# A change to a kernel

A Trainium2 kernel in raw Bass. Each change is traced through the code before it is run; then its result is given, and at the end why.

## The inputs

From the reference program:

~~~python
D_MODEL = 1024
BATCH = 1
SEQ = 1024
DEPTH = 1
CHUNK = 64
Q_BLOCK = 128
GMLP_BLOCK = 128
A_GROUPS = 4
A_GDIM = 64
A_WIDTH = A_GROUPS * A_GDIM
B_HEADS = 4
B_QK_DIM = 64
B_V_DIM = 2 * B_QK_DIM
B_WIDTH = B_HEADS * B_V_DIM
C_HEADS = 4
C_HEAD_DIM = 64
C_WIDTH = C_HEADS * C_HEAD_DIM
IDX_HEADS = 8
IDX_DIM = 32
TOPK_MAX = 256
MIX_WIDTH = A_WIDTH + B_WIDTH + C_WIDTH
FFN_HIDDEN = -(-8 * D_MODEL // (3 * 256)) * 256
OFF_A_U = 0
OFF_A_V = OFF_A_U + A_WIDTH
OFF_B_Q = OFF_A_V + A_WIDTH
OFF_B_K = OFF_B_Q + B_HEADS * 2 * B_QK_DIM
OFF_B_V = OFF_B_K + B_HEADS * 2 * B_QK_DIM
OFF_C_Q = OFF_B_V + B_WIDTH
OFF_C_K = OFF_C_Q + C_WIDTH
OFF_C_V = OFF_C_K + C_WIDTH
OFF_I_Q = OFF_C_V + C_WIDTH
OFF_I_K = OFF_I_Q + IDX_HEADS * IDX_DIM
OFF_I_W = OFF_I_K + IDX_DIM
IN_WIDTH = OFF_I_W + IDX_HEADS
DEEPNORM_ALPHA = (2 * DEPTH) ** 0.25
DEEPNORM_BETA = (8 * DEPTH) ** -0.25
LN_EPS = 1e-5
A_HEADS = 8
A_HEAD_DIM = D_MODEL // 16
A_WIDTH_2 = A_HEADS * A_HEAD_DIM
def setup_inputs(seed=0):
    out = dict(first_inputs(seed))
    for name, value in second_inputs(seed + 1).items():
        if name != "x":
            out[name + "_2"] = value
    return out
def setup_inputs(seed=0):
    import zlib
    import numpy as np
    out = dict(_drawn_inputs(seed))
    spreads = {}
    factors = {'gmlp_b_s': 3.56,
     'gmlp_ln_g': 7.953,
     'gmlp_ln_b': 29.178,
     'lam_q1': 57.376,
     'lam_k2': 98.488,
     'diff_subln_g': 3.348,
     'ln2_b': 2.683,
     'g_mix_post_2': 3.891,
     'g_ff_pre_2': 3.719,
     'g_ff_post_2': 4.078,
     'b_f_2': 64.0,
     'pool_scale_2': 3.222,
     'lam_k1': 5.859}
    for name, (base, spread) in spreads.items():
        noise = np.random.default_rng([zlib.crc32(name.encode()), seed]).standard_normal(out[name].shape)
        drawn = base * np.exp(spread * noise) if base else spread * noise
        out[name] = jnp.asarray(drawn.astype(out[name].dtype))
    for name, factor in factors.items():
        out[name] = (out[name] * factor).astype(out[name].dtype)
    return out
~~~

## The kernel

This version passes the check below. Parts that the changes do not touch are left out, as marked.

~~~python
from contextlib import ExitStack
import concourse.bass as bass
from concourse import mybir
F32 = mybir.dt.float32
F32R = mybir.dt.float32r
I32 = mybir.dt.int32
BF16 = mybir.dt.bfloat16
ALU = mybir.AluOpType
ACT = mybir.ActivationFunctionType
AX = mybir.AxisListType
P = 128
S = 1024
D = 1024
NB = S // P
KT = D // P
# ... lines 16 to 19 left out
NEG = -8e30
ALPHA = 2.0 ** 0.25
EPS_LN = 1e-5
# ... lines 23 to 27 left out
SLOPES = [2.0 ** (-2.0 * (h + 1)) for h in range(4)]
POOL_WINDOWS = (2, 4, 8, 16)
A_U, B_Q, B_V, C_Q, C_V, I_Q, I_K, I_W = 0, 512, 1536, 2048, 2560, 2816, 3072, 3104
V2, FL2, Z2, GL2 = 1024, 1536, 1544, 2568
N_ADA = 6 * D // P
RING, PARTS = 4, 3
HALF_PARTS = 2 * PARTS
SCORE_UNITS = [(b, h) for b in range(2, NB) for h in range(8)]
HALVES = (0, 1)
# ... lines 37 to 41 left out
def whole(n, dmas=1):
# ... lines 43 to 48 stand in the diff
    order = [(plain, j) for j in range(n_plain)]
    order += [(turns, i) for i in range(4, NB)]
# ... lines 51 to 56 stand in the diff
    "turn_x": ([], [None] * 4),
    "cqk": (whole(2), [0, 1]),
    "cv": (whole(4, 2), [None, None, None, 3]),
    "auv": (whole(4), [None, None, None, 3]),
# ... lines 61 to 68 stand in the diff
    "out1": (split(8), [None, None, None, 7]),
# ... lines 70 to 88 left out
    "down2": (down_steps(FFT // 2), []),
# ... lines 90 to 96 stand in the diff
    ORDER += [("sum1", half)] + [("down1", half * FT + k) for k in range(FT)]
# ... lines 98 to 110 left out
class Ledger:
    def __init__(self):
# ... lines 113 to 116 left out
        slot_free, half_free = [None] * RING, [None] * HALF_PARTS
        n_loads = n_parts = n_units = n_halves = 0
        for stage, i in ORDER:
# ... lines 120 to 126 stand in the diff
                n_loads += 1
                if kind == "seven":
                    slot_free[s] = ("low", stage, 7 * i + (5, 7)[c])
# ... lines 130 to 139 left out
                if kind:
                    assert n_halves % 2 == 0
                    self.part_before[stage, i, c] = half_free[2 * q:2 * q + 2]
# ... lines 143 to 149 stand in the diff
                    self.halves[stage, 7 * i + m] = (r, half_free[r])
                    half_free[r] = ("product", stage, 7 * i + m + 1)
                    n_halves += 1
# ... lines 153 to 160 left out
    def slot(self, stage, i, c):
        return self.chunks[stage, i, c][0]
    def loaded(self, stage, i, c):
        return self.chunks[stage, i, c][1]
    def slot_uses(self, stage, i, c):
        return self.chunks[stage, i, c][2]
    def part(self, stage, i, c):
        return self.chunks[stage, i, c][3]
    def part_uses(self, stage, i, c):
        return self.chunks[stage, i, c][4]
# ... lines 171 to 174 left out
    def pair(self, stage, i, u):
        return self.units[stage, i, u][0]
    def pair_uses(self, stage, i, u):
        return self.units[stage, i, u][1]
    def full(self, stage, i, u):
# ... lines 180 to 182 left out
        s, _, uses, q, part_uses, _, is_split = self.chunks[stage, i, chunk]
        return ("parts_used", q, part_uses + 1) if is_split else ("weights_used", s, uses + 1)
def program(nc, t, out):
    L = Ledger()
    with ExitStack() as ctx:
        def sem(name):
            return ctx.enter_context(nc.semaphore(name))
        KB = 256
        END = 186 * KB
        arena = ctx.enter_context(nc.sbuf_tensor("arena", [P, END], F32))
        arena_base = nc.sbuf_base - END * 4
        def view(kb, *dims):
            n = 1
            for d in dims:
                n *= d
            a = arena[:, int(kb * KB):int(kb * KB) + n]
            names = "abcd"[:len(dims)]
            if len(dims) > 1:
                a = a.rearrange(f"p ({' '.join(names)}) -> p {' '.join(names)}",
                                **{x: d for x, d in zip(names[1:], dims[1:])})
            return a
        def rounded(name, kb, *dims):
            return nc.alloc_sbuf_tensor_at(name, [P, *dims], F32R, offset=arena_base + kb * 1024)
        def alias(name, kb, *dims):
# ... lines 207 to 213 stand in the diff
        bqkT = view(32, 8, S)
        mixT_high, mixT_low = rounded("mixT_high", 32, KT, S), rounded("mixT_low", 120, KT, S)
# ... lines 216 to 223 left out
        score = {b: arena[:, score_off[b]:score_off[b] + P * (b + 1)] for b in range(2, NB)}
        bv = view(97, NB, 512)
        cvw = view(113, NB, 264)
        iqT = view(121.5, 2, S)
# ... lines 228 to 234 stand in the diff
        probT = view(158, 2, NB, P)
# ... lines 236 to 242 stand in the diff
        w_high, w_low = w_parts[:, :, 0, :], w_parts[:, :, 1, :]
# ... lines 244 to 259 left out
        fl, lsf_a, lsf_b = view(16, S), view(20, S), view(24, S)
# ... lines 261 to 295 left out
        ring = small("ring", P, 4, 1024)
        ident = small("ident", P, P)
        causal8 = small("causal8", P, P)
        wsT = small("wsT", P, 4, P)
        pool_w = small("pool_w", P, 2, P)
        misc = small("misc", P, 440)
        at = [0]
# ... lines 303 to 312 left out
        enough, ties = cut(6), cut(6)
        trial, reject = cut(6).bitcast(I32), cut(6).bitcast(I32)
        lam_s, lam_e, neglam = cut(2), cut(2), cut(1)
# ... lines 316 to 318 left out
        o_ssq = cut(32)
# ... lines 320 to 322 left out
        vstat = view(163.25, 3, 32)
# ... lines 324 to 326 left out
        PS = ctx.enter_context(nc.psum_tensor("PS", [P, 8, 512], F32))
        def pair(p):
            return PS[:, 2 * p:2 * p + 2, :]
# ... lines 330 to 339 left out
        weights_used = [sem(f"weights_used{s}") for s in range(RING)]
        parts_used = [sem(f"parts_used{q}") for q in range(PARTS)]
        weights_high = sem("weights_high")
        psum_full = [sem(f"psum_full{p}") for p in range(4)]
        psum_free = [sem(f"psum_free{p}") for p in range(4)]
# ... lines 345 to 349 left out
        consts_loaded = sem("consts_loaded")
# ... lines 351 to 366 stand in the diff
        xres_loaded = sem("xres_loaded")
# ... lines 368 to 385 left out
        xhat_made = [sem("xhat_made"), sem("xhat2_made")]
# ... lines 387 to 396 stand in the diff
        x3_made, out_made, out_stored = sem("x3_made"), sem("out_made"), sem("out_stored")
        class Sevens:
            def __init__(self, stage, g0, t0, p0, s0, n, x_high, x_low, t_high, t_low, temps, sums):
# ... lines 400 to 415 left out
            def part(self, n):
                q, e = divmod(L.half(self.stage, n), 2)
                return w_high[:, q, 512 * e:512 * e + 512], w_low[:, q, 512 * e:512 * e + 512]
# ... lines 419 to 572 left out
        class DownSevens:
# ... lines 574 to 599 left out
            def part(self, n):
                q, e = divmod(L.half(self.stage, n), 2)
                return w_high[:, q, 512 * e:512 * e + 512], w_low[:, q, 512 * e:512 * e + 512]
# ... lines 603 to 654 left out
            def add_hidden(self, dve, n):
# ... lines 656 to 662 left out
                if p == 2:
                    ins = dve.tensor_tensor(s, s, raw, ALU.add)
                elif p == 3:
                    ins = dve.tensor_tensor(s, s, raw, ALU.subtract)
                else:
                    ins = dve.tensor_tensor(raw if p == 4 else s, raw, s, ALU.subtract)
# ... lines 669 to 683 left out
            def add_weights(self, dve, n):
# ... lines 685 to 690 left out
                if p == 5:
                    ins = dve.tensor_tensor(raw, t, raw, ALU.subtract)
                elif p == 6:
                    ins = dve.tensor_tensor(t, t, raw, ALU.subtract)
                else:
                    ins = dve.tensor_tensor(t, raw, t, ALU.subtract)
# ... lines 697 to 793 left out
            def slot(self, u, m):
                return 2 * (u % 3) + m
# ... lines 796 to 964 left out
        def tok(b):
# ... lines 966 to 972 stand in the diff
# ... lines 973 to 997 left out
# ... lines 998 to 1005 stand in the diff
            g, half = divmod(u, 2)
            if u == 0:
                pe.wait_ge(pool_w_loaded, 64)
# ... lines 1009 to 1052 left out
        def weights_here(pe, stage, i, c):
            pe.wait_ge(weights_loaded[L.slot(stage, i, c)], L.loaded(stage, i, c))
        def split_here(pe, stage, i, c):
            pe.wait_ge(weights_used[L.slot(stage, i, c)], L.slot_uses(stage, i, c) + 1)
        def pair_here(pe, stage, i, u):
            if L.pair_uses(stage, i, u):
                pe.wait_ge(psum_free[L.pair(stage, i, u)], L.pair_uses(stage, i, u))
        def freed(eng, stage, i, u):
            eng.wait_ge(psum_free[L.pair(stage, i, u)], L.pair_uses(stage, i, u) + 1)
        def all_pairs_free(eng, stage, i=0):
# ... lines 1063 to 1065 left out
        def unit_here(eng, stage, i, u):
            kind, n, value = L.full(stage, i, u)
            eng.wait_ge({"weights_used": weights_used, "parts_used": parts_used, "psum_full": psum_full}[kind][n], value)
        def strip(of, b):
            return of[:, 2 * (b % 4):2 * (b % 4) + 2, 512 * (b // 4):512 * (b // 4) + 512]
        def half_of(h):
            return slice(512 * h, 512 * h + 512)
        def ada(pe, j):
# ... lines 1074 to 1084 left out
            mm.then_inc(weights_used[s], 1)
        def rows_out(act, g):
            last = 4 * g + 3
            act.wait_ge(weights_used[L.slot("ada", 0, last)], L.slot_uses("ada", 0, last) + 1)
            if g >= 1:
                act.wait_ge(ada_stored, 16 * g)
# ... lines 1091 to 1122 stand in the diff
                pair_here(pe, stage, 0, b)
                for k in range(tiles):
                    mm = pe.transpose(PS[:, 2 * p + k // 4, (k % 4) * P:(k % 4 + 1) * P], source(b, k), ident[:, :])
                mm.then_inc(psum_full[p], 1)
        def turn_tiles(pe, stage, i, source, apart=1):
# ... lines 1128 to 1134 left out
        def feature_tile(pe, stage, i, c, u, bank, h, x_high, x_low, tile_here=None, order=range(KT)):
# ... lines 1136 to 1146 left out
        def feature_tiles_split(pe, stage, i, h, x_high, x_low, tile_here=None):
# ... lines 1148 to 1155 left out
        def out_product(pe, stage, h, x_high, x_low, at, tile_here=None):
# ... lines 1157 to 1171 left out
        def _(pe):
# ... lines 1173 to 1220 left out
            for n, (b, h) in enumerate(SCORE_UNITS):
# ... lines 1222 to 1228 left out
                mm.then_inc(psum_full[p], 1)
                if n % 3 == 2:
                    for _ in range(1 if b < 5 else 2):
                        cqk_step(step)
# ... lines 1233 to 1248 stand in the diff
                p = L.pair("gmlp", 0, g // 2)
# ... lines 1250 to 1253 left out
                if g % 2 == 1:
                    mm.then_inc(psum_full[p], 1)
# ... lines 1256 to 1404 left out
        def _(act):
# ... lines 1406 to 1408 left out
            def link():
                act.wait_ge(act_chain, act_links[0])
            def copy_features(stage, i, dest, at=0):
                for c in range(len(STAGES[stage][0])):
                    p = L.pair(stage, i, c)
                    unit_here(act, stage, i, c)
                    act.copy(dest[:, at + c, :], flat(p)).then_inc(psum_free[p], 1)
            def copy_tiles(stage, h, u, dest):
                p = L.pair(stage, h, u)
                unit_here(act, stage, h, u)
                act.copy(dest[:, 2 * u:2 * u + 2, half_of(h)], pair(p)).then_inc(psum_free[p], 1)
# ... lines 1420 to 1466 left out
            def xhat_half(h):
                act.wait_ge(rms_rstd[0], h + 1)
                act.wait_ge(x2_stored, 16 * 4 * (h + 1))
                for b in range(4 * h, 4 * h + 4):
                    act.activation(y1[:, b, :], y1[:, b, :], ACT.Copy, scale=rstd[:, b:b + 1]).then_inc(xhat_made[0], 1)
            for b in range(NB):
                p = L.pair("turn_x", b // 4, b % 4)
                unit_here(act, "turn_x", b // 4, b % 4)
# ... lines 1475 to 1482 stand in the diff
                act.copy(iqT[:, c, :] if c < 2 else ikT[:, :], flat(p)).then_inc(psum_free[p], 1)
            for u in range(4):
                p = L.pair("cv", 0, u)
                unit_here(act, "cv", 0, u)
                act.copy(cvw[:, 2 * u:2 * u + 2, :], pair(p)[:, :, 0:264]).then_inc(psum_free[p], 1)
            def copy_cqk(i, c):
                p = L.pair("cqk", i, c)
                unit_here(act, "cqk", i, c)
                act.copy(cqkT[:, 2 * i + c, :], flat(p)).then_inc(psum_free[p], 1)
            for n, (b, h) in enumerate(SCORE_UNITS):
                p = L.pair("score", 0, n)
                unit_here(act, "score", 0, n)
                if n >= 2:
                    act.wait_ge(score_added, n - 1)
                act.activation(relu[:, n % 2, 0:P * (b + 1)], flat(p)[:, 0:P * (b + 1)], ACT.Relu
# ... lines 1498 to 1526 stand in the diff
            sparse.act(act)
# ... lines 1528 to 1705 left out
            for slot in range(2):
                act.wait_ge(hid_stored[slot], STORED2)
            for h in HALVES:
                for u in range(4):
                    copy_tiles("z2", h, u, z2T)
# ... lines 1711 to 1720 stand in the diff
            for r in (slice(0, 8), slice(64, 72)):
                act.copy(cum_r[r, :], fl[0:8, :]).then_inc(cum_high, 1)
# ... lines 1723 to 1725 left out
            def branch(i):
                act.wait_ge(merged_made, i + 1)
                act.copy(mergedT_high[:, i % KT, :], mergedT[:, i % KT, :]).then_inc(merged_high_made, 1)
# ... lines 1729 to 1892 left out
            for u in range(4):
# ... lines 1894 to 1899 left out
                act.activation(rstd[:, b:b + 1], rstd[:, b:b + 1], ACT.Sqrt, scale=1.0 / D).then_inc(rms_sqrt[3], 1)
        links = [0]
        @block.vector
        def _(dve):
            def link():
                links[0] += 1
                dve.wait_ge(dve_chain, links[0])
# ... lines 1907 to 1923 stand in the diff
                freed(dve, "cv", 0, u)
            do(dve.tensor_scalar(cvw[:, :, 256:264], cvw[:, :, 256:264], 1.0 / 16, None, ALU.mult))
            for n, (b, h) in enumerate(SCORE_UNITS):
# ... lines 1927 to 1929 left out
                if h == 0:
                    dve.tensor_scalar(score[b], relu[:, n % 2, 0:N], wcol, None, ALU.mult).then_inc(score_added, 1)
                else:
                    dve.wait_ge(score_added, n)
                    dve.scalar_tensor_tensor(out=score[b], in0=relu[:, n % 2, 0:N], scalar=wcol, in1=score[b],
                                             op0=ALU.mult, op1=ALU.add).then_inc(score_added, 1)
            dve.wait_ge(score_added, len(SCORE_UNITS))
            blocks = range(2, NB)
            for b in blocks:
                dve.memset(score[b][0:64, P * b + 64:P * b + P], FORBIDDEN).then_inc(topk_step, 1)
            steps = [len(blocks)]
            def stepped(ins):
# ... lines 1942 to 1955 stand in the diff
                count(g, ALU.is_ge, lambda n: 0.0)
            for bit in range(31, -1, -1):
# ... lines 1958 to 1963 stand in the diff
                    if bit == 31:
                        stepped(dve.tensor_scalar(trial[:, cols], reject[:, cols], 2 ** 30, None, ALU.bitwise_xor))
# ... lines 1966 to 1969 left out
# ... lines 1970 to 1975 stand in the diff
                rank = ranks[:, 0:N]
                T, left = guess(column[b]), ties[:, column[b]:column[b] + 1]
                stepped(dve.tensor_scalar(tested[b], score[b], T, None, ALU.is_equal))
                dve.wait_ge(topk_step, steps[0])
# ... lines 1980 to 1996 left out
            do(dve.tensor_scalar(vstat[:, 0, :], vstat[:, 0, :], 1.0 / 64, None, ALU.mult))
            do(dve.tensor_tensor(vg, vg, over(vstat[:, 0, :]), ALU.subtract))
# ... lines 1999 to 2006 stand in the diff
            dve.tensor_tensor(av, av, aln[:, 1:2, :].to_broadcast([P, NB, 256]), ALU.add).then_inc(v_normed, 1)
            for g in range(4):
# ... lines 2009 to 2012 left out
                ins = dve.scalar_tensor_tensor(out=ug, in0=PS[:, 2 * p + g % 2, :].rearrange("p (b c) -> p b c", c=64),
                                               scalar=bs_col[:, g:g + 1], in1=ug, op0=ALU.add, op1=ALU.mult)
# ... lines 2015 to 2022 stand in the diff
                for b in ((2 * u, 2 * u + 1) if u < 4 else ()):
                    do(dve.tensor_tensor(o_sq[:, 4 * (b % 4):4 * (b % 4) + 4, :], o_heads[b], o_heads[b], ALU.mult))
# ... lines 2025 to 2033 stand in the diff
# ... lines 2034 to 2284 left out
            for h in HALVES:
                p = L.pair("fl2", h, 0)
                unit_here(dve, "fl2", h, 0)
                dve.tensor_scalar(lsf_a[0:8, half_of(h)], PS[0:8, 2 * p, :], b_f[0:8, 0:1], None, ALU.add
                                  ).then_inc(psum_free[p], 1)
# ... lines 2290 to 2296 stand in the diff
            for g in range(2):
# ... lines 2298 to 2300 left out
                for tap in (1, 0):
                    back = 2 - tap
                    do(dve.scalar_tensor_tensor(out=y[:, back:S], in0=u[:, 0:S - back],
                                                scalar=conv_w[:, 2 * tap + g:2 * tap + g + 1], in1=y[:, back:S],
# ... lines 2305 to 2311 stand in the diff
            do(dve.tensor_tensor_scan(fl[0:8, :], lsf_b[0:8, :], lsf_a[0:8, :], 0.0, ALU.mult, ALU.add))
            dve.memset(cum_r[:, :].bitcast(F32), 0.0).then_inc(cum_done, 1)
# ... lines 2314 to 2479 left out
        def _(pool):
            def split_weight(stage, i, c):
                s, q = L.slot(stage, i, c), L.part(stage, i, c)
                pool.wait_ge(weights_loaded[s], L.loaded(stage, i, c))
                for before in L.part_before[stage, i, c]:
                    part_here(pool, before)
                pool.tensor_scalar(w_high[:, q, :], ring[:, s, :], 1.0, 1.0, ALU.mult, ALU.mult
                                   ).then_inc(weights_high, 1)
                pool.wait_ge(weights_high, L.splits_before(stage, i, c) + 1)
                pool.tensor_tensor(w_low[:, q, :], ring[:, s, :], w_high[:, q, :].bitcast(F32),
                                   ALU.subtract).then_inc(weights_used[s], 1)
# ... lines 2491 to 2500 left out
            def column(name, width=P):
                return t[name].rearrange("a (k p) -> p (a k)", p=width)
            links = [0]
            def do(ins):
                links[0] += 1
                ins.then_inc(pool_chain, 1)
                pool.wait_ge(pool_chain, links[0])
            do(pool.memset(ident[:, :], 0.0))
            pool.affine_select(out=ident[:, :], in_=ident[:, :], compare_op=ALU.not_equal, fill=1.0, base=0,
                               pattern=[[-1, P]], channel_multiplier=1).then_inc(ident_made, 1)
# ... lines 2511 to 2518 stand in the diff
            for dst, name in ((g_mix_pre, "g_mix_pre_2"), (g_ff_pre, "g_ff_pre_2"), (g_mix_post, "g_mix_post_2"),
# ... lines 2520 to 2529 left out
            assert loads == N_CONSTS
# ... lines 2531 to 2542 stand in the diff
                split_weight("out1", 0, k)
# ... lines 2544 to 2546 left out
            for g in range(2):
                pool.iota(pool_inv[:, g, :], pattern=[[1, 16]], base=1, channel_multiplier=0,
                          allow_small_or_imprecise_dtypes=True).then_inc(counts_made, 1)
# ... lines 2550 to 2597 left out
        def _(sp):
# ... lines 2599 to 2609 left out
            def feature_tile_load(stage, i, c, w, column):
                slot_free(stage, i, c)
                load(stage, i, c, ring[:, L.slot(stage, i, c), :].rearrange("p (k n) -> p k n", k=KT),
                     w.rearrange("(k p) n -> p k n", p=P)[:, :, column:column + P])
            def two_tile_load(stage, i, c, w, at):
                slot_free(stage, i, c)
                load(stage, i, c, ring[:, L.slot(stage, i, c), :].rearrange("p (k n) -> p k n", k=2),
                     w.rearrange("(k p) n -> p k n", p=P)[:, 2 * c:2 * c + 2, at:at + 512])
# ... lines 2618 to 2637 left out
            for i in range(2):
                for c in range(2):
# ... lines 2640 to 2650 stand in the diff
                for k in range(KT):
                    row_tile_load("out1", h, k, t["w_out"][0], k)
# ... lines 2653 to 2658 left out
            def hidden1(n):
                h, k = divmod(n, FT)
                at = h * PLAIN1 + k // 2 if k < 2 * PLAIN1 else k
# ... lines 2662 to 2748 left out
~~~

## The check

Each version is built for the chip and then run in the instruction-level simulator with its race detector on. The run must end, and the outputs must be finite and agree with the reference within bounds. A version can fail by a data race, a semaphore race, a deadlock, NaN or inf, wrong values, a read of memory that it has not written, or a refusal by the build. The simulator fills memory that was never written with NaN and refuses most reads of bytes that still belong to an earlier tile. The race detector takes semaphore waits and drains, with what follows from them, as order. Queue order serves between TensorE's matmuls and transposes, except in the row-tile case below; on another engine it does not order a compute instruction's write after an earlier compute instruction's read, whatever the distance. It also counts as data races, when nothing orders them, two engines on one PSUM bank and 32-partition quadrant, reads included; two matmuls from different row tiles of one tiling mode into one bank and quadrant; and two Pool instructions in which different Q7 cores both read or both write the same 16 partitions, the cores being counted from each operand's start partition. A wait on an engine's compute instruction covers its earlier compute instructions. Most reads of SBUF or PSUM bytes last written under another tensor's name are refused, padding included.

## Change 1, to the kernel above

~~~diff
--- before.py
+++ after.py
@@ -43,6 +43,8 @@
     return [(dmas, False)] * n
 def split(n):
     return [(1, True)] * n
+def alternate(n):
+    return [(1, "two")] * n
 def sevens(n):
     return [(1, "seven")] * n
 def ffn_order(plain, seven, turns, n_plain, n_seven):
@@ -51,6 +53,9 @@
     order += [(plain, n_plain + j) for j in range(n_plain)]
     return order + [(seven, g) for g in range(n_seven)]
 WEIGHT_SUMS, HIDDEN_SUMS, POOL_LOWS = (2, 3, 5, 6), (2, 3, 4, 5), (0, 1, 4)
+TOPK_GROUPS = ((7, 2, 3), (6, 5, 4))
+ACT_SUMS = (5, 6, 7)
+topk_column = {b: 3 * g + n for g, group in enumerate(TOPK_GROUPS) for n, b in enumerate(group)}
 def down_steps(n_k):
     return [(1, "down")] * (7 * n_k)
 STAGES = {
@@ -61,8 +66,8 @@
     "turn_ws": ([], [None]),
     "score": ([], [None] * len(SCORE_UNITS)),
     "gmlp": ([], [None, None]),
-    "bqk": (whole(4), [0, 1, 2, 3]),
-    "bv": (whole(4), [None, None, None, 3]),
+    "bqk": (alternate(8), [1, 3, 5, 7]),
+    "bv": (alternate(4), [None, 3]),
     "ada": (whole(N_ADA), []),
     "turn_mix": ([], [None] * NB),
     "turn_mod": ([], [None]),
@@ -90,7 +95,7 @@
     "end": ([], []),
 }
 ORDER = [("turn_x", 0), ("idx", 0), ("turn_x", 1), ("idx", 1), ("cv", 0), ("cqk", 0), ("score", 0), ("cqk", 1), ("auv", 0), ("turn_ws", 0),
-         ("bqk", 0), ("bqk", 1), ("bv", 0), ("gmlp", 0), ("ada", 0), ("turn_mix", 0), ("out1", 0), ("turn_mod", 0), ("out1", 1)]
+         ("bqk", 0), ("bv", 0), ("bqk", 1), ("bv", 1), ("gmlp", 0), ("ada", 0), ("turn_mix", 0), ("out1", 0), ("turn_mod", 0), ("out1", 1)]
 ORDER += [("turn_x1", b) for b in range(4)]
 ORDER += ffn_order("up1", "seven1", "turn_x1", PLAIN1, SEVENS1)
 for half in HALVES:
@@ -120,7 +125,7 @@
             chunks, units = STAGES[stage] if stage != "idx" else IDX[i]
             self.pairs_at[stage, i] = list(pairs)
             for c, (dmas, kind) in enumerate(chunks):
-                s, q = n_loads % RING, n_halves // 2 % PARTS
+                s, q = n_loads % RING, 1 + n_parts % 2 if kind == "two" else n_halves // 2 % PARTS
                 loads[s] += 16 * dmas
                 self.chunks[stage, i, c] = (s, loads[s], uses[s], q, parts[q], n_parts, kind)
                 self.slot_before[stage, i, c] = slot_free[s]
@@ -143,7 +148,7 @@
                     parts[q] += 1
                     half_free[2 * q:2 * q + 2] = [("part", q, parts[q])] * 2
                     n_parts += 1
-                    n_halves += 2
+                    n_halves += 0 if kind == "two" else 2
             if chunks and chunks[0][1] == "seven":
                 for m in range(7):
                     r = n_halves % HALF_PARTS
@@ -207,7 +212,7 @@
             return nc.alloc_sbuf_tensor_at(name, [P, *dims], F32, offset=arena_base + kb * 1024)
         def small(name, *shape):
             return ctx.enter_context(nc.sbuf_tensor(name, list(shape), F32))
-        xT = view(0, KT, S)
+        xT = alias("xT", 0, KT, S)
         mix = view(0, NB, 512)
         oT = nc.alloc_sbuf_tensor_at("oT", [P, 2, S], F32, offset=arena_base + 16 * 1024)
         x_tok = view(32, NB, D)
@@ -228,7 +233,8 @@
         ikT = view(129.5, S)
         ident16 = view(142, P // 2).bitcast(BF16)
         relu = view(133.5, 2, S)
-        ranks = view(165.5, S)
+        ranks = view(164, S)
+        bqkT_r, xT_r = rounded("bqkT_r", 32, KT, S), rounded("xT_r", 0, KT, S)
         tested_all = view(121.5, 2112).bitcast(BF16)
         tested = {b: tested_all[:, mask_at[b]:mask_at[b] + P * (b + 1)] for b in range(2, NB)}
         prob = [view(kb, S) for kb in (121.5, 125.5, 129.5, 133.5, 24, 28)]
@@ -236,7 +242,7 @@
         probT_c = view(32, 2, NB, 2 * P)
         ws_tok = view(159, 4, P)
         v_sq = view(121.5, NB * 4, 64)
-        dist = view(165.5, S)
+        dist, behind = view(164, S), view(158, P)
         bias8 = view(169.5, 4, S)
         o_sq = view(48, 16, P)
         w_parts = rounded("w_parts", 160, PARTS, 2, 1024)
@@ -351,16 +357,16 @@
         ws_loaded, ws_masked = sem("ws_loaded"), sem("ws_masked")
         ident_made = sem("ident_made")
         dist_made = sem("dist_made")
+        xin_high, xin_low = sem("xin_high"), sem("xin_low")
         bias_made = sem("bias_made")
-        lam_sums = sem("lam_sums")
-        lam_exps = sem("lam_exps")
+        lam_step = sem("lam_step")
         c_act_made = sem("c_act_made")
         ada_done = sem("ada_done")
         ada_rows, ada_stored = sem("ada_rows"), sem("ada_stored")
         v_normed = sem("v_normed")
-        norm_var = sem("norm_var")
-        norm_sqrt = sem("norm_sqrt")
+        norm_step = sem("norm_step")
         score_added = sem("score_added")
+        topk_masked, topk_summed = sem("topk_masked"), sem("topk_summed")
         topk_step, topk_done = sem("topk_step"), sem("topk_done")
         ident16_made = sem("ident16_made")
         mix_done = sem("mix_done")
@@ -387,10 +393,10 @@
         h_shifted = [sem("h_shifted"), sem("h2_shifted")]
         h_high_made = [sem("h_high_made"), sem("h2_high_made")]
         h_made = [sem("h_made"), sem("h2_made")]
-        fl_exp, fl_ln, cum_done = sem("fl_exp"), sem("fl_ln"), sem("cum_done")
+        fl_step, cum_done = sem("fl_step"), sem("cum_done")
         selw_made, counts_made = sem("selw_made"), sem("counts_made")
         cum_high, cum_split, causal_row_made = sem("cum_high"), sem("cum_split"), sem("causal_row_made")
-        pool_w_loaded, pool_w_zeroed = sem("pool_w_loaded"), sem("pool_w_zeroed")
+        pool_w_loaded = sem("pool_w_loaded")
         pooled, pool_mixed, br_bc_made = sem("pooled"), sem("pool_mixed"), sem("br_bc_made")
         merged_made, merged_high_made, merged_split = sem("merged_made"), sem("merged_high_made"), sem("merged_split")
         ones_made, diag_made = sem("ones_made"), sem("diag_made")
@@ -966,7 +972,7 @@
             return slice(b * P, (b + 1) * P)
         def b_bias(u, m):
             h, b = heads4[u]
-            return bias8[:, h, P * (NB - 1 - b):S], bias_made, 4
+            return bias8[:, h, P * (NB - 1 - b):S], bias_made, h + 1
         def c_bias(u, m):
             j, b = pairs2[u]
             return bias8[:, 2 * j + m, P * (NB - 1 - b):S], None, 0
@@ -998,8 +1004,8 @@
         def after_c(act, u):
             rows_c(act, u)
             if u == 4:
-                act.wait_ge(norm_var, 2)
-                act.activation(o_ssq[:, :], o_ssq[:, :], ACT.Sqrt).then_inc(norm_sqrt, 1)
+                act.wait_ge(norm_step, 3)
+                act.activation(o_ssq[:, :], o_ssq[:, :], ACT.Sqrt).then_inc(norm_step, 1)
         def pool_fill(pe, u):
             if u >= 4:
                 return
@@ -1091,32 +1097,59 @@
             act.copy(ada_row[:, g % 2, :], PS[:, 7, :]).then_inc(ada_rows, 1)
             act.wait_ge(ada_rows, g + 1)
             act.dma_start(ada_dram[:, 512 * g:512 * (g + 1)], ada_row[0:P:32, g % 2, :]).then_inc(ada_stored, 16)
-        def by_feature(pe, stage, i, source):
-            for c in range(len(STAGES[stage][0])):
-                s, p = L.slot(stage, i, c), L.pair(stage, i, c)
-                w = ring[:, s, :].rearrange("p (k n) -> p k n", k=KT)
-                weights_here(pe, stage, i, c)
-                pair_here(pe, stage, i, c)
-                for h in HALVES:
-                    for k in range(KT):
-                        mm = pe.matmul(PS[:, 2 * p + h, :], w[:, k, :], source[:, k, half_of(h)],
-                                       start=(k == 0), stop=(k == KT - 1))
-                mm.then_inc(weights_used[s], 1)
-        def by_token(pe, stage, source, width=512):
+        def by_token(pe, stage, source, width=512, by_tile=False):
             for c in range(4):
                 s = L.slot(stage, 0, c)
                 weights_here(pe, stage, 0, c)
+                steps = ([(k, b) for b in range(NB) for k in (2 * c, 2 * c + 1)] if by_tile and c == 3 else
+                         [(k, b) for k in (2 * c, 2 * c + 1) for b in range(NB)])
+                for k, b in steps:
+                    p = L.pair(stage, 0, b // 2)
+                    if k == 0 and b % 2 == 0:
+                        pair_here(pe, stage, 0, b // 2)
+                    mm = pe.matmul(PS[:, 2 * p + b % 2, 0:width], source[:, k, tok(b)],
+                                   ring[:, s, (k % 2) * width:(k % 2 + 1) * width],
+                                   start=(k == 0), stop=(k == KT - 1))
+                    if k == KT - 1 and b % 2 == 1 and b < NB - 1:
+                        mm.then_inc(psum_full[p], 1)
+                mm.then_inc(weights_used[s], 1)
+        def xin(h):
+            return (bqkT_r, xT_r)[h], xT_r
+        def in_features(pe, h):
+            x_high, x_low = xin(h)
+            for c in range(8):
+                p, q = L.pair("bqk", h, c // 2), L.part("bqk", h, c)
+                split_here(pe, "bqk", h, c)
+                if c % 2 == 0:
+                    pair_here(pe, "bqk", h, c // 2)
+                for k in range(KT):
+                    if c == 0:
+                        pe.wait_ge(xin_low, KT * h + k + 1)
+                    at = slice(k * P, (k + 1) * P)
+                    pe.matmul(PS[:, 2 * p + c % 2, :], w_high[:, q, at], x_high[:, k, half_of(1 - h)],
+                              start=(k == 0), stop=False)
+                    pe.matmul(PS[:, 2 * p + c % 2, :], w_high[:, q, at], x_low[:, k, half_of(h)], start=False, stop=False)
+                    mm = pe.matmul(PS[:, 2 * p + c % 2, :], w_low[:, q, at], x_high[:, k, half_of(1 - h)],
+                                   start=False, stop=(k == KT - 1))
+                mm.then_inc(parts_used[q], 1)
+        def in_tokens(pe, h):
+            x_high, x_low = xin(h)
+            for c in range(4):
+                q = L.part("bv", h, c)
+                split_here(pe, "bv", h, c)
                 for k in (2 * c, 2 * c + 1):
-                    for b in range(NB):
-                        p = L.pair(stage, 0, b // 2)
-                        if k == 0 and b % 2 == 0:
-                            pair_here(pe, stage, 0, b // 2)
-                        mm = pe.matmul(PS[:, 2 * p + b % 2, 0:width], source[:, k, tok(b)],
-                                       ring[:, s, (k % 2) * width:(k % 2 + 1) * width],
-                                       start=(k == 0), stop=(k == KT - 1))
-                        if k == KT - 1 and b % 2 == 1 and b < NB - 1:
+                    at = slice((k % 2) * 512, (k % 2 + 1) * 512)
+                    for n in range(4):
+                        p = L.pair("bv", h, n // 2)
+                        if k == 0 and n % 2 == 0:
+                            pair_here(pe, "bv", h, n // 2)
+                        high, low = x_high[:, k, tok(4 * (1 - h) + n)], x_low[:, k, tok(4 * h + n)]
+                        pe.matmul(PS[:, 2 * p + n % 2, :], high, w_high[:, q, at], start=(k == 0), stop=False)
+                        pe.matmul(PS[:, 2 * p + n % 2, :], high, w_low[:, q, at], start=False, stop=False)
+                        mm = pe.matmul(PS[:, 2 * p + n % 2, :], low, w_high[:, q, at], start=False, stop=(k == KT - 1))
+                        if k == KT - 1 and n == 1:
                             mm.then_inc(psum_full[p], 1)
-                mm.then_inc(weights_used[s], 1)
+                mm.then_inc(parts_used[q], 1)
         def turn_blocks(pe, stage, source, tiles):
             for b in range(NB):
                 p = L.pair(stage, 0, b)
@@ -1233,16 +1266,16 @@
                         step += 1
             for r in range(step, 64):
                 cqk_step(r)
-            by_token(pe, "auv", xT)
+            by_token(pe, "auv", xT, by_tile=True)
             pe.wait_ge(ws_masked, 1)
             p = L.pair("turn_ws", 0, 0)
             pair_here(pe, "turn_ws", 0, 0)
             for g in range(4):
                 mm = pe.transpose(PS[:, 2 * p, g * P:(g + 1) * P], ws_tok[:, g, :], ident[:, :])
             mm.then_inc(psum_full[p], 1)
-            by_feature(pe, "bqk", 0, xT)
-            by_feature(pe, "bqk", 1, xT)
-            by_token(pe, "bv", xT)
+            for h in HALVES:
+                in_features(pe, h)
+                in_tokens(pe, h)
             freed(pe, "turn_ws", 0, 0)
             pe.wait_ge(v_normed, 1)
             for g in range(4):
@@ -1475,8 +1508,8 @@
                 act.copy(xT[:, :, tok(b)], flat(p).rearrange("p (k n) -> p k n", k=KT)).then_inc(psum_free[p], 1)
             act.wait_ge(consts_loaded, 16 * N_CONSTS)
             act.activation(c_act[:, :], c_col[:, :], ACT.Silu).then_inc(c_act_made, 1)
-            act.wait_ge(lam_sums, 2)
-            act.activation(lam_e[:, :], lam_s[:, :], ACT.Exp).then_inc(lam_exps, 1)
+            act.wait_ge(lam_step, 2)
+            act.activation(lam_e[:, :], lam_s[:, :], ACT.Exp).then_inc(lam_step, 1)
             for c in range(3):
                 p = L.pair("idx", c // 2, c % 2)
                 unit_here(act, "idx", c // 2, c % 2)
@@ -1498,29 +1531,71 @@
                                ).then_inc(psum_free[p], 1)
                 if n == 38:
                     copy_cqk(0, 0)
-            copy_cqk(0, 1)
-            for c in range(2):
-                copy_cqk(1, c)
-            act.wait_ge(score_added, len(SCORE_UNITS))
-            for u in range(4):
+            summed = [0]
+            def sum_masks():
+                for b in (b for group in TOPK_GROUPS for b in group if b in ACT_SUMS):
+                    summed[0] += 1
+                    act.wait_ge(topk_masked, summed[0])
+                    act.activation(tested[b], tested[b], ACT.Square, accum_out=enough[:, topk_column[b]:topk_column[b] + 1]
+                                   ).then_inc(topk_summed, 1)
+            def copy_auv(u):
                 p = L.pair("auv", 0, u)
                 unit_here(act, "auv", 0, u)
                 chained(act.activation(au[:, 2 * u:2 * u + 2, :], pair(p)[:, :, 0:256], ACT.Gelu_apprx_tanh))
                 act.activation(av[:, 2 * u:2 * u + 2, :], pair(p)[:, :, 256:512], ACT.Gelu_apprx_tanh
                                ).then_inc(psum_free[p], 1)
-            link()
-            p = L.pair("turn_ws", 0, 0)
-            unit_here(act, "turn_ws", 0, 0)
-            act.copy(wsT[:, :, :].rearrange("p g n -> p (g n)"), PS[:, 2 * p, :]).then_inc(psum_free[p], 1)
-            copy_features("bqk", 0, bqkT)
-            copy_features("bqk", 1, bqkT, 4)
-            act.wait_ge(norm_var, 1)
-            act.activation(vstat[:, 1, :], vstat[:, 1, :], ACT.Sqrt).then_inc(norm_sqrt, 1)
+            def copy_ws():
+                link()
+                p = L.pair("turn_ws", 0, 0)
+                unit_here(act, "turn_ws", 0, 0)
+                act.copy(wsT[:, :, :].rearrange("p g n -> p (g n)"), PS[:, 2 * p, :]).then_inc(psum_free[p], 1)
+            def copy_bv(h, u):
+                p = L.pair("bv", h, u)
+                unit_here(act, "bv", h, u)
+                act.copy(bv[:, 4 * h + 2 * u:4 * h + 2 * u + 2, :], pair(p)).then_inc(psum_free[p], 1)
+            def high_in(h, k):
+                for b in range(4 * h, 4 * h + 4) if k == 0 else ():
+                    freed(act, "turn_x", b // 4, b % 4)
+                if h == 1 and k % 2 == 0:
+                    q = L.part("bv", 0, k // 2)
+                    act.wait_ge(parts_used[q], L.part_uses("bv", 0, k // 2) + 1)
+                act.copy(xin(h)[0][:, k, half_of(1 - h)], xT[:, k, half_of(h)]).then_inc(xin_high, 1)
+            def beside_bit(i):
+                if i == 0:
+                    copy_cqk(0, 1)
+                if i == 2:
+                    copy_cqk(1, 0)
+                if i == 5:
+                    copy_cqk(1, 1)
+                    act.wait_ge(score_added, len(SCORE_UNITS))
+                if 6 <= i < 14:
+                    high_in(0, i - 6)
+                if 14 <= i < 18:
+                    copy_auv(i - 14)
+                if i == 17:
+                    copy_ws()
+                if i in (18, 20, 23, 25):
+                    copy_tiles("bqk", 0, (18, 20, 23, 25).index(i), bqkT)
+                if 25 <= i < 29:
+                    high_in(1, 2 * (i - 25))
+                    high_in(1, 2 * (i - 25) + 1)
+                if i == 28:
+                    copy_bv(0, 0)
+                    copy_bv(0, 1)
+            sum_masks()
+            for i in range(32):
+                sum_masks()
+                beside_bit(i)
             for u in range(4):
-                p = L.pair("bv", 0, u)
-                unit_here(act, "bv", 0, u)
-                act.copy(bv[:, 2 * u:2 * u + 2, :], pair(p)).then_inc(psum_free[p], 1)
-            act.wait_ge(bias_made, 4)
+                copy_tiles("bqk", 1, u, bqkT)
+            act.wait_ge(norm_step, 1)
+            act.activation(vstat[:, 1, :], vstat[:, 1, :], ACT.Sqrt).then_inc(norm_step, 1)
+            for u in range(2):
+                copy_bv(1, u)
+            act.wait_ge(dist_made, 5)
+            for h in range(4):
+                act.activation(bias8[:, h, :], dist, ACT.Copy, scale=-8.0 * SLOPES[h]).then_inc(dist_made, 1)
+            act.wait_ge(dist_made, 5 + 4)
             act.wait_ge(c_act_made, 1)
             act.copy(c_wide, c_act[:, :].unsqueeze(2).to_broadcast([P, KT, 32])).then_inc(c_act_made, 1)
             diff.act(act)
@@ -1711,10 +1786,10 @@
             for u in range(4):
                 copy_tiles("qk2", 0, u, qk2T)
             copy_tiles("qk2", 1, 0, qk2T)
-            act.wait_ge(fl_exp, 1)
+            act.wait_ge(fl_step, 1)
             chained(act.activation(lsf_b[0:8, :], lsf_b[0:8, :], ACT.Exp, scale=-1.0))
             link()
-            act.activation(lsf_b[0:8, :], lsf_b[0:8, :], ACT.Ln, bias=1.0).then_inc(fl_ln, 1)
+            act.activation(lsf_b[0:8, :], lsf_b[0:8, :], ACT.Ln, bias=1.0).then_inc(fl_step, 1)
             for u in range(1, 4):
                 copy_tiles("qk2", 1, u, qk2T)
             act.wait_ge(cum_done, 1)
@@ -1907,17 +1982,12 @@
             def do(ins):
                 ins.then_inc(dve_chain, 1)
                 link()
-            dve.wait_ge(dist_made, 1)
-            do(dve.scalar_tensor_tensor(out=dist, in0=dist, scalar=-1.0, in1=dist, op0=ALU.mult, op1=ALU.max))
-            for h in range(4):
-                do(dve.tensor_scalar(bias8[:, h, :], dist, -8.0 * SLOPES[h], None, ALU.mult))
-                dve.memset(bias8[0:64, h, S - 64:S], NEG).then_inc(bias_made, 1)
             dve.wait_ge(consts_loaded, 16 * N_CONSTS)
             for j in range(2):
                 dve.tensor_tensor_reduce(out=vstat_lam[:, j, :], in0=lam_v[:, 2 * j, :], in1=lam_v[:, 2 * j + 1, :],
                                          scale=1.0, scalar=0.0, op0=ALU.mult, op1=ALU.add,
-                                         accum_out=lam_s[:, j:j + 1]).then_inc(lam_sums, 1)
-            dve.wait_ge(lam_exps, 1)
+                                         accum_out=lam_s[:, j:j + 1]).then_inc(lam_step, 1)
+            dve.wait_ge(lam_step, 3)
             do(dve.tensor_tensor(neglam[:, :], lam_e[:, 1:2], lam_e[:, 0:1], ALU.subtract))
             do(dve.tensor_scalar(neglam[:, :], neglam[:, :], -LAM_INIT, None, ALU.add))
             for u in range(4):
@@ -1942,14 +2012,17 @@
                 ins.then_inc(topk_step, 1)
                 steps[0] += 1
             dve.wait_ge(topk_step, steps[0])
-            groups = ((2, 3, 7), (4, 5, 6))
-            counted = {}
-            column = {b: 3 * g + n for g, group in enumerate(groups) for n, b in enumerate(group)}
+            groups, column = TOPK_GROUPS, topk_column
+            counted, masked, masks = {}, {}, [0]
             def count(g, op, threshold):
                 for b in groups[g]:
-                    stepped(dve.tensor_scalar(tested[b], score[b], threshold(column[b]), None, op, ALU.add,
-                                              accum_out=enough[:, column[b]:column[b] + 1]))
-                counted[g] = steps[0]
+                    if b in ACT_SUMS:
+                        dve.tensor_scalar(tested[b], score[b], threshold(column[b]), None, op).then_inc(topk_masked, 1)
+                        masks[0] += 1
+                    else:
+                        stepped(dve.tensor_scalar(tested[b], score[b], threshold(column[b]), None, op, ALU.add,
+                                                  accum_out=enough[:, column[b]:column[b] + 1]))
+                counted[g], masked[g] = steps[0], masks[0]
             def guess(n):
                 return trial[:, n:n + 1].bitcast(F32)
             for g in range(2):
@@ -1958,6 +2031,7 @@
                 for g in range(2):
                     cols = slice(3 * g, 3 * g + 3)
                     dve.wait_ge(topk_step, counted[g])
+                    dve.wait_ge(topk_summed, masked[g])
                     stepped(dve.tensor_scalar(reject[:, cols], enough[:, cols], float(TOPK),
                                               -1.0 if bit == 31 else float(2 ** bit), ALU.is_lt, ALU.mult))
                     dve.wait_ge(topk_step, steps[0])
@@ -1970,6 +2044,7 @@
                     dve.wait_ge(topk_step, steps[0])
                     count(g, ALU.is_ge if bit else ALU.is_gt, guess)
             dve.wait_ge(topk_step, steps[0])
+            dve.wait_ge(topk_summed, masks[0])
             stepped(dve.tensor_scalar(ties[:, :], enough[:, :], -1.0, float(TOPK), ALU.mult, ALU.add))
             for n, b in enumerate(blocks):
                 N = P * (b + 1)
@@ -1999,8 +2074,8 @@
             do(dve.tensor_tensor(v_sq, vg, vg, ALU.mult))
             do(dve.tensor_reduce(vstat[:, 1, :], v_sq, AX.X, ALU.add))
             dve.tensor_scalar(vstat[:, 1, :], vstat[:, 1, :], 1.0 / 64, EPS_LN, ALU.mult, ALU.add
-                              ).then_inc(norm_var, 1)
-            dve.wait_ge(norm_sqrt, 1)
+                              ).then_inc(norm_step, 1)
+            dve.wait_ge(norm_step, 2)
             do(dve.reciprocal(vstat[:, 2, :], vstat[:, 1, :]))
             do(dve.tensor_tensor(vg, vg, over(vstat[:, 2, :]), ALU.mult))
             do(dve.tensor_tensor(av, av, aln[:, 0:1, :].to_broadcast([P, NB, 256]), ALU.mult))
@@ -2015,8 +2090,9 @@
                 ins.then_inc(psum_free[p] if g % 2 else dve_chain, 1)
                 if g % 2 == 0:
                     link()
-            for u in range(4):
-                freed(dve, "bv", 0, u)
+            for h in HALVES:
+                for u in range(2):
+                    freed(dve, "bv", h, u)
             diff.dve(dve, link)
             o_heads = [mix[:, b, 0:512].rearrange("p (h e) -> p h e", e=P) for b in range(NB)]
             def normalise_heads(u):
@@ -2025,9 +2101,9 @@
                 if u in (1, 3):
                     do(dve.tensor_reduce(o_ssq[:, 8 * u - 8:8 * u + 8], o_sq[:, 0:16, :], AX.X, ALU.add))
                 if u == 3:
-                    dve.tensor_scalar(o_ssq[:, :], o_ssq[:, :], 1.0 / P, EPS_LN, ALU.mult, ALU.add).then_inc(norm_var, 1)
+                    dve.tensor_scalar(o_ssq[:, :], o_ssq[:, :], 1.0 / P, EPS_LN, ALU.mult, ALU.add).then_inc(norm_step, 1)
                 if u == 5:
-                    dve.wait_ge(norm_sqrt, 2)
+                    dve.wait_ge(norm_step, 4)
                     do(dve.reciprocal(o_ssq[:, :], o_ssq[:, :]))
                     do(dve.tensor_scalar(o_ssq[:, :], o_ssq[:, :], 1.0 - LAM_INIT, None, ALU.mult))
                 if 6 <= u < 6 + NB:
@@ -2290,7 +2366,7 @@
                 freed(dve, "fl2", h, 0)
             dve.wait_ge(selw_made, 5)
             dve.scalar_tensor_tensor(out=lsf_b[0:8, :], in0=lsf_a[0:8, :], scalar=-1.0, in1=lsf_a[0:8, :],
-                                     op0=ALU.mult, op1=ALU.max).then_inc(fl_exp, 1)
+                                     op0=ALU.mult, op1=ALU.max).then_inc(fl_step, 1)
             for h in HALVES:
                 for u in range(4):
                     freed(dve, "z2", h, u)
@@ -2305,7 +2381,7 @@
                                                 op0=ALU.mult, op1=ALU.add))
                 do(dve.tensor_tensor(z2T[:, 4 + g, :], y, z2T[:, 4 + g, :], ALU.mult))
                 dve.sem_inc(br_bc_made, 1)
-            dve.wait_ge(fl_ln, 1)
+            dve.wait_ge(fl_step, 2)
             do(dve.scalar_tensor_tensor(out=lsf_a[0:8, :], in0=lsf_a[0:8, :], scalar=0.0, in1=lsf_b[0:8, :],
                                         op0=ALU.min, op1=ALU.subtract))
             do(dve.memset(lsf_b[0:8, :], 1.0))
@@ -2511,8 +2587,6 @@
             do(pool.memset(causal8[:, :], 0.0))
             pool.affine_select(out=causal8[:, :], in_=causal8[:, :], compare_op=ALU.is_ge, fill=NEG, base=0,
                                pattern=[[-1, P]], channel_multiplier=1).then_inc(ident_made, 1)
-            pool.iota(dist, pattern=[[-1, S]], base=S - P, channel_multiplier=1,
-                      allow_small_or_imprecise_dtypes=True).then_inc(dist_made, 1)
             pool.wait_ge(x_loaded[NB - 1], 16)
             load(c_col[:, :], column("c_2"))
             load(b_ada[:, :], column("b_ada_2"))
@@ -2531,12 +2605,55 @@
             pool.dma_start(ws_tok, t["gmlp_w_s"].rearrange("a g t s -> t (a g) s")).then_inc(ws_loaded, 16)
             pool.wait_ge(ws_loaded, 16)
             pool.memset(ws_tok[0:64, :, 64:128], 0.0).then_inc(ws_masked, 1)
-            pool.memset(pool_w[:, :, :], 0.0).then_inc(pool_w_zeroed, 1)
-            pool.wait_ge(pool_w_zeroed, 1)
+            do(pool.memset(pool_w[:, :, :], 0.0))
             for g in range(4):
                 r = slice(64 * (g % 2), 64 * (g % 2) + 64)
                 pool.dma_start(pool_w[r, g // 2, r], t["w_pool_2"][0, g]).then_inc(pool_w_loaded, 16)
+            def low_in(h, k):
+                pool.wait_ge(xin_high, KT * h + k + 1)
+                pool.tensor_tensor(xT_r[:, k, half_of(h)], xT[:, k, half_of(h)],
+                                   xin(h)[0][:, k, half_of(1 - h)].bitcast(F32), ALU.subtract).then_inc(xin_low, 1)
+            for c in range(2):
+                split_weight("bqk", 0, c)
+            for k in range(KT):
+                if k % 2 == 0 and k < 6:
+                    s = L.slot("auv", 0, k // 2)
+                    pool.wait_ge(weights_used[s], L.slot_uses("auv", 0, k // 2) + 1)
+                if k == 6:
+                    unit_here(pool, "auv", 0, 1)
+                low_in(0, k)
+            for c in range(2, 8):
+                split_weight("bqk", 0, c)
+            for c in range(3):
+                split_weight("bv", 0, c)
+            low_in(1, 0)
+            low_in(1, 1)
+            split_weight("bv", 0, 3)
+            low_in(1, 2)
+            low_in(1, 3)
+            split_weight("bqk", 1, 0)
+            low_in(1, 4)
+            low_in(1, 5)
+            split_weight("bqk", 1, 1)
+            low_in(1, 6)
+            low_in(1, 7)
+            for c in range(2, 8):
+                split_weight("bqk", 1, c)
+            for c in range(4):
+                split_weight("bv", 1, c)
             pool.wait_ge(topk_done, NB - 2)
+            pool.iota(dist, pattern=[[-1, S]], base=S - P, channel_multiplier=1,
+                      allow_small_or_imprecise_dtypes=True).then_inc(dist_made, 1)
+            pool.iota(behind, pattern=[[1, P]], base=0, channel_multiplier=-1,
+                      allow_small_or_imprecise_dtypes=True).then_inc(dist_made, 1)
+            pool.wait_ge(dist_made, 2)
+            for part in (dist[:, S - P:S], behind):
+                pool.tensor_scalar(part, part, 0.0, None, ALU.max).then_inc(dist_made, 1)
+            pool.wait_ge(dist_made, 4)
+            pool.tensor_tensor(dist[:, S - P:S], dist[:, S - P:S], behind, ALU.add).then_inc(dist_made, 1)
+            for h in range(4):
+                pool.wait_ge(dist_made, 5 + h + 1)
+                pool.memset(bias8[0:64, h, S - 64:S], NEG).then_inc(bias_made, 1)
             pool.tensor_copy(ident16, ident[:, :]).then_inc(ident16_made, 1)
             pool.wait_ge(sparse.out_stored, sparse.n_out)
             for k in range(2):
@@ -2640,11 +2757,11 @@
                     feature_tile_load("cqk", i, c, w1, C_Q + (2 * i + c) * P)
             for c in range(4):
                 two_tile_load("auv", 0, c, w1, A_U)
-            for i in range(2):
+            for h in HALVES:
+                for c in range(8):
+                    feature_tile_load("bqk", h, c, w1, B_Q + c * P)
                 for c in range(4):
-                    feature_tile_load("bqk", i, c, w1, B_Q + i * 512 + c * P)
-            for c in range(4):
-                two_tile_load("bv", 0, c, w1, B_V)
+                    two_tile_load("bv", h, c, w1, B_V)
             for j in range(N_ADA):
                 feature_tile_load("ada", 0, j, t["w_ada_2"][0], j * P)
             for h in HALVES:
~~~

### Trace

1. The diff, hunk by hunk.
 - `alternate(n)` adds kind "two". `TOPK_GROUPS`, `ACT_SUMS` and `topk_column` are new.
 - bqk becomes 8 split chunks per pass and bv 4, both run twice; ORDER becomes bqk0, bv0, bqk1, bv1.
 - Ledger: "two" takes part `1 + n_parts % 2` and leaves `n_halves` alone.
 - `xT` gets its own name; `bqkT_r` (32 KiB) and `xT_r` (0 KiB) are added; `ranks` and `dist` move to 164, and `behind` sits at 158.
 - Semaphores: `lam_step`, `norm_step` and `fl_step` merge pairs; `xin_high`, `xin_low`, `topk_masked` and `topk_summed` are new; `pool_w_zeroed` goes.
 - `b_bias` waits for h + 1.
 - PE: `by_tile`, `in_features`, `in_tokens`.
 - ACT: mask sums and copies beside each bit, and bias8 built from dist.
 - DVE: bias code removed, some counts without an accumulator, `freed` for bv twice.
 - Pool: `low_in`, splits, distance and bias memsets. SP: loads repeated per half.

2. Ledger parts. From `n_parts = 0`, bqk0 c=0..7 use q = 1,2,1,2,..., bv0 (n_parts 8..11) uses 1,2,1,2, and pass 1 does the same through 23. `half_free[2q:2q+2]` becomes `("part", q, parts[q])`, so the split of c=2 waits for the use of c=0. Pool issues splits in ledger order, with `low_in` between them, so `weights_high >= splits_before + 1` counts correctly. out1 still begins at q=0 with `n_halves` even. This closes.

3. Space. w_parts is 3 parts of 8 KiB from 160: part 0 is 160-168, part 1 168-176, part 2 176-184. "two" uses only 168-184. ranks at 164-168 stops where part 1 starts; vstat ends near 163.63; ws_tok is 159-161. bias8 covers 169.5-185.5, on parts 1 and 2. Could ACT write bias8 while PE reads weights? ACT first runs `copy_bv(1, 1)`, whose `unit_here` waits for the last `parts_used` of bv1. That closes it.

4. Splitting x, half 0. `high_in(0,k)` writes `bqkT_r[:, k, 512:1024]`; `low_in(0,k)` writes `xT_r[:, k, 0:512]` over xT. Does auv still read those bytes? For k = 0, 2, 4 Pool waits for `weights_used` of auv chunk k//2, which covers tiles k and k+1. At k=6 it waits for auv unit 1. With `by_tile`, chunk 3 runs b outermost, and that unit's `psum_full` comes after b=3, k=7, so blocks 0-3 are finished. Earlier PE work on xT is covered too. x_tok under bqkT_r was read by transposes whose units ACT has already waited for. Closed.

5. Half 1. `high_in(1,k)` writes `xT_r[:, k, 0:512]`, the lows of half 0. Their last reader is bv0 chunk k//2, and ACT waits at even k for `part_uses + 1`. `low_in(1,k)` writes half 1 after `xin_high >= 8+k+1`, which implies auv is over. Names: `xT` half 1 is still xT's own writing when read; the matmuls read `bqkT_r` and `xT_r` where those names wrote last. For h=1, `half_of(1 - h)` is 0:512 for highs and `half_of(h)` is 512:1024 for lows, as written.

6. bqkT over bqkT_r. `copy_tiles("bqk", 0, u, bqkT)` writes columns 0:512, while bqkT_r occupies 512:1024. `copy_tiles("bqk", 1, ...)` writes 512:1024 after bqk1 chunk 1, and PE order puts that after bv0, the last reader of bqkT_r. No overlap is left.

7. PSUM. With bqk0 on pairs a..a+3, auv u1,u2,u3 and turn_ws precede them on the same pairs; bv0 takes a, a+1; bqk1 takes a+2, a+3, a, a+1; bv1 takes a+2, a+3; gmlp a, a+1. Each bank has one group open, started at k=0. In bv, unit 0 signals at k=7, n=1 and unit 1 by chunk 3's `parts_used`, matching `[None, 3]`.

8. Deadlock. ACT frees auv at i=14..17 and turn_ws at 17, before bqk0 u0 at 18. bv0 needs bqk0 u0,u1 (i=18, 20). At i=25 ACT waits for bv0 c0, which Pool split before `low_in(1,0)`. At i=28 it waits for bv0 c3, which Pool splits after `low_in(1,1)`; those highs come at i=25. bqk1 u2 needs `copy_bv(0,0)` at i=28. bv1 needs bqk1 u0,u1, copied after the loop. No cycle appears. Pool waits for `topk_done` only after all splits; ACT's `dist_made >= 5` comes after `norm_step >= 1`, which DVE gives without needing Pool's bias.

9. Top-k rounds. DVE counts once, then 32 times: 33. ACT runs `sum_masks()` 1 + 32 = 33. Order per round is 7, then 6, 5 on both sides; total 99. Can DVE overwrite tested[7], or trial, while something reads it? `wait_ge(topk_summed, masked[g])` implies that ACT's Square and the mask instruction before it are finished. `enough` columns are rewritten only after a mask that follows the completed reject. `ties` waits for masks[0]. Square of 0/1 keeps the count, and `enough` is fp32.

10. Merged semaphores. `lam_step`: DVE 1, 2, ACT waits 2 and makes 3, DVE waits 3. `norm_step`: 1 DVE, 2 ACT, 3 DVE, 4 ACT, each behind the wait for the one before. `fl_step`: 1, then 2. `dist_made`: Pool 1..5, ACT 6..9 after 5, Pool waits 6..9 for each head. None can be met by another increment.

11. Distance. dist is 896 - i + p, non-negative for i < 896. In the last 128 columns max(p-j,0) + max(j-p,0) is |p-j|. Pool waits at 2 and 4 order the steps, and dist follows `topk_done`, after ranks. `bias8[0:64, h, S-64:S]` is memset after ACT's copy of head h, and `bias_made >= h + 1` covers it. ACT's old wait on `bias_made` is replaced by `dist_made >= 9`, so later ACT writes over dist follow its reads. The sparse pass has no bias wait, but it follows diff, whose head 3 waits for 4.

12. Loads: `B_Q + c * P` for c = 0..7 reaches 512..1535, bv uses B_V in both passes, and the slot layout matches `k * P` and `(k % 2) * 512`. The new matmuls take F32R operands on both sides; Pool operands are all in SBUF. Some other residents of 158 and 164-165.5 are in lines left out and are not judged.

13. Forecast: no fault was found. The riskiest access is `low_in` writing xT in place while auv may read it, closed by the waits on auv chunks and on auv unit 1 at k=6. The version should pass; the residual risk is a hidden view in the moved regions.

Verdict before the run: it passes the check (chance of passing: 84 in 100).

### Result

The version passed the check. It also gave the right result on a Trainium2 chip.

## Why change 1 passed

A near version read memory that it had not written, or went out of bounds:

~~~text
RuntimeError: Attempt to read data for sbuf tensor x_here_54 (id: 12) accessed memory that's potentially conflicting with
  - arena (line 197, 
~~~

From that version to this one:

~~~diff
--- before.py
+++ after.py
@@ -213,5 +213,5 @@
         def small(name, *shape):
             return ctx.enter_context(nc.sbuf_tensor(name, list(shape), F32))
-        xT = view(0, KT, S)
+        xT = alias("xT", 0, KT, S)
         mix = view(0, NB, 512)
         oT = nc.alloc_sbuf_tensor_at("oT", [P, 2, S], F32, offset=arena_base + 16 * 1024)
@@ -236,5 +236,4 @@
         ranks = view(164, S)
         bqkT_r, xT_r = rounded("bqkT_r", 32, KT, S), rounded("xT_r", 0, KT, S)
-        x_here = alias("x_here", 0, KT, S)
         tested_all = view(121.5, 2112).bitcast(BF16)
         tested = {b: tested_all[:, mask_at[b]:mask_at[b] + P * (b + 1)] for b in range(2, NB)}
@@ -1556,4 +1555,6 @@
                 act.copy(bv[:, 4 * h + 2 * u:4 * h + 2 * u + 2, :], pair(p)).then_inc(psum_free[p], 1)
             def high_in(h, k):
+                for b in range(4 * h, 4 * h + 4) if k == 0 else ():
+                    freed(act, "turn_x", b // 4, b % 4)
                 if h == 1 and k % 2 == 0:
                     q = L.part("bv", 0, k // 2)
@@ -2611,5 +2612,5 @@
             def low_in(h, k):
                 pool.wait_ge(xin_high, KT * h + k + 1)
-                pool.tensor_tensor(xT_r[:, k, half_of(h)], x_here[:, k, half_of(h)],
+                pool.tensor_tensor(xT_r[:, k, half_of(h)], xT[:, k, half_of(h)],
                                    xin(h)[0][:, k, half_of(1 - h)].bitcast(F32), ALU.subtract).then_inc(xin_low, 1)
             for c in range(2):
~~~

The easiest place to break is the in-place split in `low_in`. Pool reads `xT[:, k, half_of(h)]` and writes `xT_r[:, k, half_of(h)]` over the same bytes. The check refuses most reads of bytes last written under another tensor's name, this Pool read among them, so here the reading name must be the writing one. `xT = alias("xT", 0, KT, S)` ensures that: ACT's transpose copies into `xT[:, :, tok(b)]` and the reads in `high_in` and `low_in` all go under `xT`, before `xT_r` is written there for that k and half.

In the near version `xT` was a view of `arena`, and `low_in` read through `x_here = alias("x_here", 0, KT, S)`, a name that nothing printed writes. Its message names exactly that pair: sbuf tensor `x_here_54` conflicting with `arena`. The rule comes from the check's text and the message, not from a skill page.

The values are kept apart in time by the `weights_used` waits on auv chunks at k = 0, 2, 4, by `unit_here(pool, "auv", 0, 1)` at k = 6, and for half 1 by `parts_used` of bv. The fix also added `freed(act, "turn_x", ...)` in `high_in`, which orders ACT's reads of `xT` after ACT's own copies. For half 1, whether that wait is needed beside the order coming through PE is not run.

The trace in hindsight. The forecast was right. Steps 4 and 5 decided it: the waits on auv, and the line "the matmuls read `bqkT_r` and `xT_r` where those names wrote last". The recount agrees: 33 rounds of three masks make 99, n_parts runs 0 to 23, and bias8 spans 169.5 to 185.5.

Two reasons are thin. Step 5 checks the name `xT` for half 1 alone, not for `low_in(0, k)`, and the final step ranks the timing above the naming that the near version broke. The added `freed(act, "turn_x", ...)` is not mentioned at all. Step 12 leaves some other residents near 158 and 164 to left-out lines; the pass settles that doubt. Step 11's claim that sparse is safe behind diff rests partly on left-out lines.

To carry over. When a change splits a buffer in place through a second typed tensor on the same bytes, check for each read that the tensor name reading is the one that last wrote those bytes, besides the semaphore that orders the overwrite after the old readers.
